# A change to a kernel

A Trainium2 kernel in raw Bass. Each change is traced through the code before it is run; then its result is given, and at the end why.

## The inputs

From the reference program:

~~~python
D_MODEL = 2048
BATCH = 1
SEQ = 512
DEPTH = 1
DEC_BATCH = 8
DEC_SEQ = 8
PAST_LEN = 4096
PAGE_SIZE = 128
HEAD_DIM = 128
N_Q_HEADS = 8
N_KV_HEADS = 2
ATTN_W = N_Q_HEADS * HEAD_DIM
KV_W = N_KV_HEADS * HEAD_DIM
LRU_W = D_MODEL // 2
N_LRU_BLOCKS = 8
LRU_BLOCK = LRU_W // N_LRU_BLOCKS
CONV_W = 4
LRU_C = 8.0
MIX_W = ATTN_W + LRU_W
IN_W = ATTN_W + 2 * KV_W + 2 * LRU_W
D_FF = 4 * D_MODEL
WINDOW = 128
ATTN_BLOCK = WINDOW
N_BUCKETS = 32
MAX_DISTANCE = 128
N_META = 16
EPS = 1e-6
kernel_name = "hymba_griffin_swa_sink_hybrid_step"
_drawn_inputs = setup_inputs
def setup_inputs(seed: int = 0) -> dict:
    key = jax.random.key(seed)
    ks = jax.random.split(key, 32)
    f32 = jnp.float32
    def nrm(k, shape, scale):
        return jax.random.normal(k, shape, f32) * scale
    kv_buf = min(WINDOW, PAST_LEN)
    u = jax.random.uniform(ks[15], (DEPTH, LRU_W), f32, 0.9, 0.999)
    a0 = u ** (1.0 / LRU_C)
    lru_lambda = jnp.log(a0) - jnp.log1p(-a0)
    return {
        "x_prompt": nrm(ks[0], (BATCH, SEQ, D_MODEL), 1.0),
        "x_sample": nrm(ks[1], (DEC_BATCH, DEC_SEQ, D_MODEL), 1.0),
        "cache_k_win": nrm(ks[2], (DEPTH, DEC_BATCH, kv_buf, N_KV_HEADS, HEAD_DIM), 1.0),
        "cache_v_win": nrm(ks[3], (DEPTH, DEC_BATCH, kv_buf, N_KV_HEADS, HEAD_DIM), 1.0),
        "state_conv": nrm(ks[4], (DEPTH, DEC_BATCH, CONV_W - 1, LRU_W), 1.0),
        "state_lru": nrm(ks[5], (DEPTH, DEC_BATCH, LRU_W), 0.5),
        "meta_tokens": nrm(ks[6], (N_META, D_MODEL), 1.0),
        "norm_mix_g": 1.0 + nrm(ks[7], (DEPTH, D_MODEL), 0.02),
        "w_in": nrm(ks[8], (DEPTH, D_MODEL, IN_W), D_MODEL ** -0.5),
        "conv_w": nrm(ks[9], (DEPTH, CONV_W, LRU_W), CONV_W ** -0.5),
        "conv_b": nrm(ks[10], (DEPTH, LRU_W), 0.01),
        "w_gate_a": nrm(ks[11], (DEPTH, N_LRU_BLOCKS, LRU_BLOCK, LRU_BLOCK), LRU_BLOCK ** -0.5),
        "b_gate_a": nrm(ks[12], (DEPTH, LRU_W), 0.01),
        "w_gate_x": nrm(ks[13], (DEPTH, N_LRU_BLOCKS, LRU_BLOCK, LRU_BLOCK), LRU_BLOCK ** -0.5),
        "b_gate_x": nrm(ks[14], (DEPTH, LRU_W), 0.01),
        "lru_lambda": lru_lambda,
        "attn_sinks": nrm(ks[16], (DEPTH, N_Q_HEADS), 1.0),
        "rel_bias": nrm(ks[17], (N_BUCKETS, N_Q_HEADS), 0.5),
        "attn_out_g": 1.0 + nrm(ks[18], (DEPTH, ATTN_W), 0.02),
        "rec_out_g": 1.0 + nrm(ks[19], (DEPTH, LRU_W), 0.02),
        "w_out": nrm(ks[20], (DEPTH, MIX_W, D_MODEL), MIX_W ** -0.5),
        "norm_mlp_g": 1.0 + nrm(ks[21], (DEPTH, D_MODEL), 0.02),
        "w_up": nrm(ks[22], (DEPTH, D_MODEL, D_FF), D_MODEL ** -0.5),
        "w_down": nrm(ks[23], (DEPTH, D_FF, D_MODEL), D_FF ** -0.5),
        "final_norm_g": 1.0 + nrm(ks[24], (D_MODEL,), 0.02),
    }
def setup_inputs(seed=0):
    import zlib
    import numpy as np
    out = dict(_drawn_inputs(seed))
    spreads = {}
    factors = {'b_gate_a': 24.069,
     'b_gate_x': 8.0,
     'attn_sinks': 8.0,
     'attn_out_g': 72.186,
     'rec_out_g': 68.452,
     'norm_mlp_g': 13.315,
     'final_norm_g': 22.616}
    for name, (base, spread) in spreads.items():
        noise = np.random.default_rng([zlib.crc32(name.encode()), seed]).standard_normal(out[name].shape)
        drawn = base * np.exp(spread * noise) if base else spread * noise
        out[name] = __import__('jax').numpy.asarray(drawn.astype(out[name].dtype))
    for name, factor in factors.items():
        out[name] = (out[name] * factor).astype(out[name].dtype)
    return out
~~~

## The kernel

This version passes the check below. Parts that the changes do not touch are left out, as marked.

~~~python
from contextlib import ExitStack
import numpy as np
import concourse.bass as bass
from concourse import mybir
F32 = mybir.dt.float32
F32R = mybir.dt.float32r
ALU = mybir.AluOpType
ACT = mybir.ActivationFunctionType
AX = mybir.AxisListType
P = 128
D_MODEL = 2048
SEQ = 512
# ... lines 13 to 48 left out
SLABS = SLABS_IN + SLABS_OUT
G_OUT = 2 * NB + HEADS + 2 * KV
G_MLP = G_OUT + 2 * KT
X_POOL = 4
NORM_X, NORM_ALL = (0, T), (META, TA)
NORM_HALF = [(0, HA), (HA, HA)]
SCALE = 128 ** -0.5
MASKED = -1e30
GY = 384
GELU_C = float(np.sqrt(2.0 / np.pi))
GELU_K = 0.044715 ** 0.5
_COLS = [("g_mix", KT), ("conv_w", CONV_W * NB), ("conv_b", NB), ("b_a", NB), ("b_x", NB), ("lam", NB),
         ("g_att", HEADS), ("g_rec", NB), ("g_mlp", KT), ("g_fin", KT), ("sink_p", HEADS), ("sink_s", KV),
         ("h0", NB * DEC_B * HIST), ("hist", (NB + 1) * DEC_B * HIST)]
COL = {}
_at = 0
for _n, _w in _COLS:
    COL[_n] = (_at, _w)
    _at += _w
NPAR = _at
UNITS = [("prompt", i, g) for g in range(KV) for i in range(SEQ // P)] + [("sample", i, g) for g in range(KV) for i in range(2)]
NU = len(UNITS)
NU_PROMPT = SEQ // P * KV
UP = D_FF // (2 * P)
DEPTH = KT // 2
DOWN = UP + DEPTH - 1
TILES2 = UP + DOWN
QSLOTS = DEPTH + 1
HW = HA
CW = 4 * HW
def window(v):
    if v < UP:
        return list(range(DEPTH))
    t = v - UP
    return list(range(max(0, t - DEPTH + 1), min(t + 1, UP)))
UP_SLOT = [8, 0, 1, 5, 2, 3, 4, 6]
EARLY = 4
TURN = 4
def quad_at(v, j):
# ... lines 88 to 93 stand in the diff
W_FREED = [5, 6, 7, 3]
W_AT = [0]
for _v in range(TILES2):
    W_AT.append(W_AT[-1] + 4 * P * P * len(window(_v)))
EVACS = [7 if _v < UP or _v >= 2 * UP - 1 else 6 for _v in range(TILES2)]
EV = [sum(EVACS[:_v]) for _v in range(TILES2 + 1)]
HOMES = 11
HOME = []
for _v in range(TILES2):
    _t = _v - UP
    if 1 <= _t <= 3:
        HOME.append(1 + _t)
    elif _t > UP:
        HOME.append(5 + _t - UP - 1)
    else:
        HOME.append(_v % 2)
def stores_before(v):
    return sum(HOME[w] == HOME[v] for w in range(min(v, 2 * UP - 1)))
def loads_upto(v):
    return sum(HOME[w] == HOME[v] for w in range(UP, v + 1))
def norm_blocks(cols):
    c0, width = cols
    n = width // P
    return [c0 + t * P for t in range(n)] + [c0 + width - P], width - n * P
def keys_of(i):
    if i == 0:
        return 0, META + P, [(0, META, 0), (1, P, META)]
    return META + (i - 1) * P, 2 * P, [(i, P, 0), (i + 1, P, P)]
class Steps:
    def __init__(self, eng, sem):
        self.eng, self.sem, self.base, self.k = eng, sem, 0, 0
    def loop(self, base):
        self.base, self.k = base, 0
    def wait(self):
        self.eng.wait_ge(self.sem, self.base + self.k)
    def __call__(self, ins):
        self.k += 1
        ins.then_inc(self.sem, 1)
        self.wait()
def hymba_layer(nc, weights, x_t, params, consts, rel_bias, onehot, gy_mask, w_gates, cache_kt, cache_v,
                cache_k_rows, cache_v_rows, w_mlp, y_t, kv_t, conv_o, lru_o, keep_k, keep_v):
# ... lines 135 to 140 stand in the diff
    top = [base]
    def region(size):
        at = top[0]
        top[0] = at + (size + 31) // 32 * 32
        return at
    def sb(name, shape, dt, offset):
        return nc.alloc_sbuf_tensor_at(name, [P] + shape, dt, offset=offset)
    def small(name, shape, dt=F32):
        return sb(name, shape, dt, region(4 * int(np.prod(shape))))
    QUAD = 2 * 7 * HW * 4
    CB = CW * 4
    quads_at = region(QSLOTS * QUAD)
    stage_at = region(4 * CB)
    sums_at = region(CB)
    blocks_at = region(6 * SLAB * 4)
    t2_at = region(SLAB * 4)
    pairs_at = region(3 * 2 * SLAB * 4)
    reg_a = quads_at
    reg_low = reg_a + 2 * KT * TILE
    reg_x = quads_at + 5 * QUAD
    reg_h = quads_at + (QSLOTS - 1) * QUAD
    xact = sb("xact", [2, 2, KT // 2, T], F32R, reg_a)
    def act_tile(lo, k):
        return xact[:, k // 8, lo, k % 8, :]
    ring_at = blocks_at + 3 * SLAB * 4
    w_raw = sb("w_raw", [RAW, SLAB], F32, ring_at)
    ring_at += RAW * SLAB * 4
    w_hi = [sb(f"w_hi{i}", [SLAB_K, P], F32R, ring_at + SLAB * 4 * o) for i, o in enumerate((2, 1, 5, 6))]
    w_lo = [sb(f"w_lo{i}", [SLAB_K, P], F32R, ring_at + SLAB * 4 * o) for i, o in enumerate((3, 4, 0, 7))]
    par = small("par", [NPAR])
    con = small("con", [2, P])
    rb = small("rb", [T])
    nrm = small("nrm", [4, 5])
    nrm_b = small("nrm_b", [4, 5])
    assert top[0] <= nc.sbuf_usable_end, top[0] - nc.sbuf_usable_end
    quad = sb("quad", [QSLOTS, 2, 7, HW], F32R, quads_at)
# ... lines 177 to 182 stand in the diff
    w_pair = sb("w_pair", [3, 2, SLAB_K, P], F32R, pairs_at)
    ramp = sb("ramp", [3, 4, HW], F32, quads_at + 6 * QUAD)
    fin = sb("fin", [3, 4, HW], F32, quads_at + 3 * QUAD)
    fin_b = sb("fin_b", [3, 4, HW], F32, quads_at + 4 * QUAD)
    fin_sq = sb("fin_sq", [4, HW], F32, stage_at + 2 * CB)
    fin_acc = sb("fin_acc", [4, HW], F32, stage_at + 3 * CB)
    fin_diag = sb("fin_diag", [2, HW], F32, quads_at + 5 * QUAD)
    fin_rb = sb("fin_rb", [2, HW], F32, quads_at + 5 * QUAD + 2 * HW * 4)
    def home(v):
        b = HOME[v]
        if b < 2:
            return stage[:, b, :, :]
        if b < 5:
            return ramp[:, b - 2, :, :]
        return fin[:, b - 5, :, :] if b < 8 else fin_b[:, b - 8, :, :]
    top[0] = reg_low
    gate_w = small("gate_w", [2, P])
    conv_out = small("conv_out", [NB, 9, HIST])
    lru_out = small("lru_out", [NB, 1 + DEC_B])
    stat = small("stat", [3, 6, GQ])
    mlp_b = small("mlp_b", [T])
    assert top[0] <= reg_x
    top[0] = reg_x + KT * TILE
    acc = small("acc", [T])
    sq = small("sq", [2, T])
    sp2 = small("sp2", [NB])
    spt = small("spt", [4, NB])
    half_b = small("half_b", [2, NB])
    mlp_a = small("mlp_a", [T])
    assert top[0] <= reg_h
    diag = mlp_b
    rn_rec, rn_att = mlp_a, mlp_b
    ident, ones = con[:, 0, :], con[:, 1, :]
    x_raw = sb("x_raw", [KT, T], F32, reg_x)
    h_res = sb("h_res", [KT, TA], F32, reg_x)
    xp = sb("xp", [CONV_IN], F32, reg_x)
    LB = (CONV_IN * 4 + 31) // 32 * 32
    xc = sb("xc", [LT], F32, reg_x + LB)
    t_a = sb("t_a", [LT], F32, reg_x + 2 * LB)
# ... lines 222 to 248 left out
    def sem(name):
        return ctx.enter_context(nc.semaphore(name))
# ... lines 251 to 293 left out
    sqrt_ready = sem("sqrt_ready")
    rec_ready = sem("rec_ready")
    rec_squared = sem("rec_squared")
    rec_added = sem("rec_added")
    rec_scaled = sem("rec_scaled")
    vt_ready = sem("vt_ready")
    v_copied = sem("v_copied")
    qs_ready = sem("qs_ready")
    s_ready = sem("s_ready")
    negmax_ready = sem("negmax_ready")
    exp_ready = sem("exp_ready")
    probs_ready = sem("probs_ready")
    pt_ready = sem("pt_ready")
    pt_copied = sem("pt_copied")
    o_ready = sem("o_ready")
    o_copied = sem("o_copied")
    o_added = sem("o_added")
    h_half = sem("h_half")
    h_ready = sem("h_ready")
    h_squared = sem("h_squared")
    h_added = sem("h_added")
    e21_ready = sem("e21_ready")
    h_stored = sem("h_stored")
    blk_landed = [sem(f"blk_landed{i}") for i in range(6)]
    wh_ready = sem("wh_ready")
    wl_ready = sem("wl_ready")
    w_summed = sem("w_summed")
    prod_done = sem("prod_done")
    evac = sem("evac")
    s1_ready = sem("s1_ready")
    n5_ready = sem("n5_ready")
    seeded = sem("seeded")
    relu_ready = sem("relu_ready")
    hid_squared = sem("hid_squared")
    home_stored = [sem(f"home_stored{i}") for i in range(2 + 3)]
    base_landed = [sem(f"base_landed{i}") for i in range(HOMES)]
    a21_ready = sem("a21_ready")
    u_ready = sem("u_ready")
    hid_landed = sem("hid_landed")
# ... lines 333 to 338 stand in the diff
    fin_added = sem("fin_added")
    fin_scaled = sem("fin_scaled")
    fin_rb_ready = sem("fin_rb_ready")
    y_ready = sem("y_ready")
    y_pool_ready = sem("y_pool_ready")
    stored = sem("stored")
    dve_step = sem("dve_step")
    act_step = sem("act_step")
    pool_step = sem("pool_step")
    def col(name, i=0, n=1):
        a = COL[name][0]
        return par[:, a + i:a + i + n]
    def dcol(name, i):
        return par[:, bass.ds(i + COL[name][0], 1)]
    def acc_pair(b, width=HA):
        return ps[:, 2 * b:2 * b + 2, 0:width]
    def live(buf, k=None):
        return halves(buf[:, META:T] if k is None else buf[:, k, META:T])
    def live_at(flat, k):
        return flat[:, bass.ds(k * T + META, TA)]
    def sample(buf, at):
        return buf[:, at:at + DEC_B * SEQ_S].rearrange("p (b t) -> p b t", b=DEC_B)
    rec_f = rec[:, :, :].rearrange("p k t -> p (k t)")
    kv_f = kv[:, :, :].rearrange("p k t -> p (k t)")
    q_f = q[:, :, :].rearrange("p k t -> p (k t)")
    h_f = h_res[:, :, :].rearrange("p k t -> p (k t)")
    conv_f = conv_out[:, :, :, :].rearrange("p n s t -> p (n s t)")
    lru_f = lru_out[:, :, :].rearrange("p n s -> p (n s)")
    def halves(ap):
        return ap.rearrange("p (h n) -> p h n", h=2)
    def h_tile(m):
        return h_f[:, bass.ds(m * TA, TA)] if not isinstance(m, int) else h_res[:, m, :]
    def w_block(v, b):
        return blk[:, (4 * v + b) % 6, 0:len(window(v)) * P]
    def w_operand(v, i):
        flat = w_t2[:, 0:len(window(v)) * P] if i == 3 else w_block(v, [0, 3, 3, None, 0, 1, 2][i])
        return flat.rearrange("p (k n) -> p k n", n=P)
    def w_half(v, i, lo):
        return w_pair[:, (7 * v + i) % 3, lo, 0:len(window(v)), :]
    def quad_src(n):
        return quad_in[:, (n % 2 if n < DEPTH else 1), :, :]
# ... lines 380 to 385 stand in the diff
            return DEPTH
        if UP <= v < 2 * UP - 1:
            return DEPTH + v - UP + 1
        return None
    def diff_formed(v):
        if v == UP - 1:
            return DEPTH + 1
        return None if v == UP else quad_formed(v)
    def blk_wait(eng, v, b):
        eng.wait_ge(blk_landed[(4 * v + b) % 6], 16 * ((4 * v + b) // 6 + 1))
    block = ctx.enter_context(nc.Block())
    @block.sync
    def _(sp):
        def raw_load(i, slot, wait):
            if wait:
                sp.wait_ge(hi_ready, i * RAW + (slot - 1))
                sp.wait_ge(lo_ready, i * RAW + (slot - 1))
            sp.dma_start(w_raw[:, slot, :], weights_v[i, slot]).then_inc(raw_landed[slot], 16)
        weights_v = weights.rearrange("(i j) p n -> i j p n", j=RAW)
        x_v = x_t.rearrange("(k p) t -> p k t", p=P)
        def x_load(i):
            sp.dma_start(x_raw[:, 2 * i:2 * i + 2, :], x_v[:, 2 * i:2 * i + 2, :]).then_inc(x_landed[i], 16)
        sp.dma_start(par[:, :], params).then_inc(par_landed, 16)
        raw_load(0, 0, False)
        x_load(0)
        raw_load(0, 1, False)
        for i in range(1, 5):
            x_load(i)
        sp.dma_start(con[:, :, :], consts).then_inc(con_landed, 16)
        sp.dma_start(oneh[0:BUCKETS, :], onehot).then_inc(rel_landed, 16)
        sp.dma_start(relb[0:BUCKETS, :], rel_bias).then_inc(rel_landed, 16)
        sp.dma_start(gym[0:HEADS, :], gy_mask).then_inc(rel_landed, 16)
        raw_load(1, 0, True)
        x_load(5)
        raw_load(1, 1, True)
        x_load(6)
        x_load(7)
        sp.dma_start(gate_w[:, :, :], w_gates[0]).then_inc(gate_landed, 16)
        with sp.Fori(2, SLABS // RAW) as i:
            for j in range(RAW):
                raw_load(i, j, True)
        def w_load(v, b):
            if v >= TILES2:
                return
            g = 4 * v + b
            if g >= 6:
                vo, bo = divmod(g - 6, 4)
                sp.wait_ge(wl_ready, 7 * vo + W_FREED[bo])
            elif g == 3:
                sp.wait_ge(hi_ready, SLABS)
                sp.wait_ge(lo_ready, SLABS)
            elif g == 5:
                sp.wait_ge(slab_used, SLABS)
            n = P * P * len(window(v))
            at = W_AT[v] + b * n
            sp.dma_start(w_block(v, b), w_mlp[at:at + n].rearrange("(p n) -> p n", p=P)).then_inc(blk_landed[g % 6], 16)
        def home_flat(v):
            return home(v).rearrange("p b n -> p (b n)")
        def store_hid(v):
            sp.wait_ge(hid_squared, v + 1)
            sp.dma_start(hid_dram[v], home_flat(v)).then_inc(home_stored[HOME[v]], 16)
        def store_sum(v):
            sp.wait_ge(evac, EV[v + 1])
            sp.dma_start(h_dram[(v - UP) % DEPTH], home_flat(v)).then_inc(home_stored[HOME[v]], 16)
        def base_load(v):
            t = v - UP
            if t < DEPTH:
                sp.wait_ge(h_stored, 48 * DEPTH)
            else:
                sp.wait_ge(home_stored[HOME[v - DEPTH]], 16 * (stores_before(v - DEPTH) + 1))
            if HOME[v] < 2:
                sp.wait_ge(home_stored[HOME[v]], 16 * stores_before(v))
            sp.dma_start(home_flat(v), h_dram[t % DEPTH]).then_inc(base_landed[HOME[v]], 16)
# ... lines 459 to 467 stand in the diff
        w_load(1, 1)
        for v in range(TILES2):
            if v == UP:
                sp.wait_ge(prod_done, 7 * UP)
                for t in (1, 2, 3):
                    base_load(UP + t)
                hid_load(2)
            if v == 2 * UP - 1:
                sp.wait_ge(prod_done, 7 * v)
                for t in (1, 2, 3):
                    base_load(2 * UP + t)
            if v == 2 * UP:
                sp.wait_ge(prod_done, 7 * v)
                for t in (4, 5, 6):
                    base_load(2 * UP + t)
            if UP < v <= 2 * UP - 1:
                store_sum(v - 1)
            if v <= UP:
                w_load(v + 1, 2)
                if v >= 1:
                    store_hid(v - 1)
            if UP - 1 <= v < 2 * UP and HOME[v + 1] < 2:
                base_load(v + 1)
            if v > UP:
                w_load(v + 1, 2)
            w_load(v + 1, 3)
            if v == UP - 14:
                hid_load(0)
            if v == UP - 8:
                hid_load(1)
            if UP < v < 2 * UP - 2:
# ... lines 499 to 504 stand in the diff
        for half in (1, 0):
            for i in range(5):
                sp.wait_ge(y_ready, (1 - half) * 5 + i + 1)
                y_store(half, 3 + i)
                if i in (1, 3, 4):
                    k = (1, 3, 4).index(i)
                    sp.wait_ge(y_pool_ready, (1 - half) * 3 + k + 1)
                    y_store(half, k)
        sp.wait_ge(h_stored, 48 * DEPTH)
        for b in range(2 + 3):
            sp.wait_ge(home_stored[b], 16 * sum(HOME[w] == b for w in range(2 * UP - 1)))
        sp.wait_ge(stored, 16 * (2 + 16 + 3))
    @block.tensor
    def _(pe):
        def products(slot, k, buf, kk, first, last, meta=False):
            c0, width = (0, HALF) if meta else (META, HA)
            wh, wl = w_hi[slot][:, k, :], w_lo[slot][:, k, :]
            for part, (w, lo) in enumerate(((wh, 0), (wh, 1), (wl, 0))):
                for half in range(2):
                    ins = nc.tensor.matmul(ps[:, 2 * buf + half, 0:width], w,
                                           act_tile(lo, kk)[:, c0 + half * width:c0 + (half + 1) * width],
                                           start=first and part == 0, stop=last and part == 2)
            return ins
        def slab(s, slot, buf, k0, first, last, ready=None, meta=False):
            pe.wait_ge(hi_ready, s + 1)
            pe.wait_ge(lo_ready, s + 1)
            for k in range(SLAB_K):
                if ready is not None:
                    ready(k)
                ins = products(slot, k, buf, k0 + k, first and k == 0, last and k == SLAB_K - 1, meta)
            ins.then_inc(slab_used, 1)
        def group(g, s, slot, buf, meta=False):
            pe.wait_ge(group_out, g - 1)
            slab(s, slot, buf, 0, True, False, meta=meta)
            slab(s + 1, slot + 1, buf, 8, False, True, meta=meta)
        def token_sums(*parts, cols=NORM_ALL, bank=7):
            for t, c in enumerate(norm_blocks(cols)[0]):
                for j, part in enumerate(parts):
# ... lines 543 to 627 left out
        def scores(u):
            kind, i, g = UNITS[u]
# ... lines 630 to 632 left out
            if kind == "prompt":
# ... lines 634 to 646 left out
        def turned(u):
            kind, i, g = UNITS[u]
# ... lines 649 to 651 left out
            if kind == "prompt":
# ... lines 653 to 660 left out
        def weighted(u):
            kind, i, g = UNITS[u]
# ... lines 663 to 666 left out
            if kind == "prompt":
# ... lines 668 to 720 left out
        def bank_free(v, i):
# ... lines 722 to 724 left out
            elif v >= UP and i in SEEDED:
                pe.wait_ge(seeded, 4 * (v - UP) + SEEDED.index(i) + 1)
# ... lines 727 to 733 left out
        def product(v, i, quads, opens, closes):
            wh, wl = w_half(v, i, 0), w_half(v, i, 1)
            sow = not (v >= UP and i in SEEDED)
            for j in quads:
                k, slot = j - window(v)[0], quad_at(v, j)
                for step, (w, lo) in enumerate(((wh, 0), (wh, 1), (wl, 0))):
                    ins = nc.tensor.matmul(ps[:, i, 0:HW], w[:, k, :], quad[:, slot, lo, X_OPERAND[i], :],
# ... lines 741 to 744 left out
        def first_unit():
# ... lines 746 to 760 left out
            for i in range(3, 7):
                bank_free(0, i)
                pe.wait_ge(wl_ready, i + 1)
                if i == 3:
                    pe.wait_ge(diff_lo, DEPTH)
# ... lines 766 to 769 left out
        def unit(v):
# ... lines 771 to 775 left out
            for i in range(7):
# ... lines 777 to 780 left out
                if i == 3:
                    pe.wait_ge(diff_lo, newest + 1)
# ... lines 783 to 798 left out
    def _(act):
# ... lines 800 to 824 left out
        act.dma_start(gy_dram.ap(), gy[0:HEADS, :].rearrange("h (o y) -> h o y", o=1).to_broadcast([HEADS, P, GY]))\
# ... lines 826 to 909 left out
        def exps(u):
            kind, i, g = UNITS[u]
            act.wait_ge(negmax_ready, u + 1)
            if kind == "prompt":
# ... lines 914 to 925 left out
        def pt_copy(u):
            kind, i, g = UNITS[u]
# ... lines 928 to 930 left out
            if kind == "prompt" and i > 0:
                nc.scalar.activation(probs_t[:, :, :, :], ps[:, 0:2, :].rearrange("p c (h n) -> p c h n", h=GQ),
                                     ACT.Copy).then_inc(pt_copied, 1)
            elif kind == "prompt":
# ... lines 935 to 941 left out
        def out(u):
            kind, i, g = UNITS[u]
            act.wait_ge(o_ready, u + 1)
            if kind == "prompt":
# ... lines 946 to 990 left out
        def store_h(j):
# ... lines 992 to 995 left out
            act.dma_start(at[:, 3 * HW:CW], part[:, 3, :]).then_inc(h_stored, 16)
        def gain_h(n):
            if n >= 2:
                act.wait_ge(quad_lo, n - 1)
                act.wait_ge(diff_ready, 3 * (n - 1))
            nc.scalar.activation(quad_src(n)[:, 0:4:3, :], halves(h_tile(2 * n)), ACT.Copy,
                                 scale=col("g_mlp", 2 * n)).then_inc(u_ready, 1)
            nc.scalar.activation(quad_src(n)[:, 1:3, :], halves(h_tile(2 * n + 1)), ACT.Copy,
                                 scale=col("g_mlp", 2 * n + 1)).then_inc(u_ready, 1)
        def gain_psum(n):
            act.wait_ge(quad_lo, n)
            act.wait_ge(diff_ready, 3 * n)
            nc.scalar.activation(ps[:, 4, 0:HW], h_tile(2 * n)[:, 0:HW], ACT.Copy, scale=col("g_mlp", 2 * n))\
                .then_inc(u_ready, 1)
            nc.scalar.activation(ps[:, 5:7, 0:HW], halves(h_tile(2 * n + 1)), ACT.Copy, scale=col("g_mlp", 2 * n + 1))\
                .then_inc(u_ready, 1)
        def quad_high(n):
            if n < EARLY:
                act.wait_ge(u_ready, 2 * n + 2)
                if n in (1, 2):
                    act.wait_ge(slab_used, SLABS - TURN)
                if n == 3:
                    act.wait_ge(h_stored, 48 * 4)
                    act.wait_ge(e21_ready, 4)
            elif n < DEPTH:
                act.wait_ge(slab_used, SLABS)
                if n == 4:
                    act.wait_ge(group_out, G_MLP)
                if n == DEPTH - 1:
                    act.wait_ge(h_stored, 48 * DEPTH)
                    act.wait_ge(u_ready, 2 * n + 2)
                    act.wait_ge(diff_ready, 3 * n)
            else:
                act.wait_ge(hid_landed, 16 * (n - DEPTH + 1))
                if n == DEPTH:
                    act.wait_ge(rb_ready, 5)
                else:
                    act.wait_ge(prod_done, 7 * (UP if n <= 2 * DEPTH else UP + n - DEPTH - 1))
            if EARLY <= n < DEPTH:
                nc.scalar.activation(quad[:, quad_slot(n), 0, 0, :], h_tile(2 * n)[:, 0:HW], ACT.Copy,
                                     scale=col("g_mlp", 2 * n))
                nc.scalar.activation(quad[:, quad_slot(n), 0, 1:3, :], halves(h_tile(2 * n + 1)), ACT.Copy,
                                     scale=col("g_mlp", 2 * n + 1)).then_inc(quad_hi, 1)
# ... lines 1039 to 1045 stand in the diff
                return
            o = 7 * v + i
            if o >= 3:
                act.wait_ge(prod_done, o - 2)
            else:
                act.wait_ge(slab_used, SLABS - 3 + [0, 1, 3][i])
            if i in (0, 1, 6):
                blk_wait(act, v, {0: 0, 1: 3, 6: 2}[i])
            else:
                act.wait_ge(w_summed, 4 * v + {4: 1, 3: 2, 2: 3, 5: 4}[i])
            nc.scalar.activation(w_half(v, i, 0), w_operand(v, i), ACT.Copy).then_inc(wh_ready, 1)
        def seed(v, i):
            k = SEEDED.index(i)
            if k == 0:
                act.wait_ge(base_landed[HOME[v]], 16 * loads_upto(v))
            act.wait_ge(evac, EV[v - 1] + {1: 1, 2: 4, 5: 5, 6: EVACS[v - 1]}[i])
            nc.scalar.activation(ps[:, i, 0:HW], home(v)[:, {1: 0, 2: 3, 5: 2, 6: 1}[i], :], ACT.Copy,
                                 scale=1.0 if i in (1, 2) else -1.0).then_inc(seeded, 1)
        def unit(v):
            n = quad_formed(v)
            more = UP <= v + 1 < TILES2
            act.wait_ge(prod_done, 7 * v + 1)
            if v >= 1:
                act.wait_ge(evac, EV[v - 1] + 2)
            nc.scalar.activation(part[:, 0, :], ps[:, 0, 0:HW], ACT.Copy).then_inc(s1_ready, 1)
            w_round(v, 3)
            w_round(v, 4)
            if 1 <= v <= UP:
                act.wait_ge(relu_ready, v)
                nc.scalar.activation(home(v - 1), home(v - 1), ACT.Square).then_inc(hid_squared, 1)
            if n is not None:
                quad_high(n)
            w_round(v, 5)
            w_round(v, 6)
            if n is not None:
                diff_high(n)
            act.wait_ge(prod_done, 7 * v + 5)
            if v >= 1:
                act.wait_ge(evac, EV[v - 1] + 4)
# ... lines 1085 to 1137 left out
        def fin_square(f):
            v = 2 * UP - 1 + f
            act.wait_ge(evac, EV[v + 1])
            if f == 0:
                act.wait_ge(diff_lo, DEPTH + UP)
                nc.scalar.activation(fin_acc[:, :, :], home(v), ACT.Square).then_inc(fin_squared, 1)
            else:
                if f > 1:
                    act.wait_ge(fin_added, f - 1)
                nc.scalar.activation(fin_sq[:, :, :], home(v), ACT.Square).then_inc(fin_squared, 1)
            act.wait_ge(fin_squared, f + 1)
            p = (f - 1) % DEPTH
            nc.scalar.activation(home(v)[:, 0:4:3, :], home(v)[:, 0:4:3, :], ACT.Copy, scale=col("g_fin", 2 * p))\
                .then_inc(fin_scaled, 1)
            nc.scalar.activation(home(v)[:, 1:3, :], home(v)[:, 1:3, :], ACT.Copy, scale=col("g_fin", 2 * p + 1))\
# ... lines 1153 to 1160 left out
        nc.scalar.activation(fin_sq[:, 2:4, :], home(v)[:, 2:4, :], ACT.Square).then_inc(fin_squared, 1)
        act.wait_ge(evac, EV[v + 1])
        nc.scalar.activation(fin_sq[:, 0:2, :], home(v)[:, 0:2, :], ACT.Square).then_inc(fin_squared, 1)
# ... lines 1164 to 1169 left out
    def _(pool):
        step = Steps(pool, pool_step)
        def w_low(s, slot, free=True):
# ... lines 1173 to 1176 left out
            nc.gpsimd.tensor_tensor(w_lo[slot][:, :, :], w_raw[:, slot % RAW, :].rearrange("p (k n) -> p k n", k=SLAB_K),
                                    w_hi[slot][:, :, :].bitcast(F32), ALU.subtract).then_inc(lo_ready, 1)
# ... lines 1179 to 1258 left out
        for u in range(NU):
            if u < NB:
                pool.wait_ge(xhi_ready, KT + u + 1)
                nc.gpsimd.tensor_tensor(act_tile(1, 8 + u)[:, META:T], rec[:, u, META:T], act_tile(0, 8 + u)[:, META:T].bitcast(F32),
                                        ALU.subtract).then_inc(rec_lo_ready, 1)
            kind, i, g = UNITS[u]
            pool.wait_ge(o_copied, u + 1)
            if kind == "prompt":
# ... lines 1267 to 1292 left out
        def diff_low(n):
            pool.wait_ge(diff_hi, n + 1)
            nc.gpsimd.tensor_tensor(quad[:, quad_slot(n), 1, 3:7, :], diff_buf(n), quad[:, quad_slot(n), 0, 3:7, :].bitcast(F32),
                                    ALU.subtract).then_inc(diff_lo, 1)
# ... lines 1297 to 1303 left out
        pool.wait_ge(diff_lo, 1)
# ... lines 1305 to 1319 left out
        for half in (1, 0):
            pool.wait_ge(fin_rb_ready, 2 - half)
            r = fin_rb[:, half:half + 1, :].to_broadcast([P, 2, HW])
            for f in range(3):
                y = home(2 * UP - 1 + f)[:, 2 * half:2 * half + 2, :]
                nc.gpsimd.tensor_tensor(y, y, r, ALU.mult).then_inc(y_pool_ready, 1)
    @block.vector
    def _(dve):
        step = Steps(dve, dve_step)
        v = nc.vector
        def diagonals(n, features, cols=NORM_ALL, bank=7, at=nrm, dst=diag):
# ... lines 1331 to 1343 left out
            step(v.tensor_tensor(dst[:, full:full + rest], ident[:, P - rest:P], r[:, nb - 1:nb].to_broadcast([P, rest]),
                                 ALU.mult))
            v.tensor_tensor(dst[:, 0:full].rearrange("p (b n) -> p b n", n=P),
                            ident.rearrange("p (o n) -> p o n", o=1).to_broadcast([P, nb - 1, P]),
                            r[:, 0:nb - 1].rearrange("p (b o) -> p b o", o=1).to_broadcast([P, nb - 1, P]),
# ... lines 1349 to 1374 left out
        v.tensor_tensor(w_lo[0][:, :, :], w_raw[:, 0, :].rearrange("p (k n) -> p k n", k=SLAB_K),
                        w_hi[0][:, :, :].bitcast(F32), ALU.subtract).then_inc(lo_ready, 1)
        for k in range(KT):
            dve.wait_ge(xhi_ready, k + 1)
            v.scalar_tensor_tensor(act_tile(1, k)[:, :], x_raw[:, k, :], col("g_mix", k), act_tile(0, k)[:, :].bitcast(F32),
                                   ALU.mult, ALU.subtract).then_inc(xlo_ready, 1)
# ... lines 1381 to 1469 left out
        def unit_rows(u):
            kind, i, g = UNITS[u]
            return (keys_of(i)[1], slice(0, GQ)) if kind == "prompt" else (P + TS, slice(0, 1))
        def front(u):
            kind, i, g = UNITS[u]
# ... lines 1475 to 1482 left out
            if kind == "prompt":
# ... lines 1484 to 1495 left out
            v.tensor_tensor(st[:, 2, hs_], sink, st[:, 0, hs_], ALU.subtract).then_inc(negmax_ready, 1)
        def norm(u):
            kind, i, g = UNITS[u]
# ... lines 1499 to 1503 left out
            if kind == "prompt":
                p = probs[u % 3][:, :, 0:nk]
                r = st[:, 5, :].rearrange("p (h o) -> p h o", o=1).to_broadcast([P, GQ, nk])
# ... lines 1507 to 1511 left out
        for u in range(NU + 1):
            if u == 2:
                dve.wait_ge(slab_used, SLABS_IN)
                v.tensor_tensor(live(q, HEADS - 1), acc_pair(1), live(rb), ALU.mult).then_inc(group_out, 1)
            if u < NU:
                front(u)
            if 1 <= u <= NU:
                norm(u - 1)
        for k in range(HEADS):
            dve.wait_ge(xhi_ready, KT + NB + k + 1)
            v.scalar_tensor_tensor(act_tile(1, k)[:, META:T], q[:, k, META:T], col("g_att", k), act_tile(0, k)[:, META:T].bitcast(F32),
                                   ALU.mult, ALU.subtract).then_inc(xlo_ready, 1)
        def add_half(i, buf, tile, rn, done):
            dve.wait_ge(slab_used, i + (S_OUT + 1))
            v.tensor_tensor(live(half_out), acc_pair(buf), live(rn), ALU.mult).then_inc(group_out, 1)
            dve.wait_ge(group_out, i + (G_OUT + 1))
            v.tensor_tensor(tile, tile, half_out[:, META:T], ALU.add).then_inc(done, 1)
        def base_sum(j):
            if not isinstance(j, int) or j > 0:
                dve.wait_ge(h_stored, j * 48)
            dve.wait_ge(h_ready, j * 2 + 2)
            v.tensor_tensor(part[:, 3, :], h_f[:, bass.ds(j * 2 * TA + HW, HW)], h_f[:, bass.ds(j * 2 * TA + TA + HW, HW)],
                            ALU.add).then_inc(e21_ready, 1)
        def quad_wait(n):
            if n < DEPTH:
                dve.wait_ge(u_ready, 2 * n + 2)
            else:
                dve.wait_ge(hid_landed, 16 * (n - DEPTH + 1))
        def quad_diff(n):
            turned = EARLY <= n < DEPTH
            if turned:
                v.tensor_scalar(part[:, n % 2, :], h_tile(2 * n)[:, HW:TA], col("g_mlp", 2 * n), None, ALU.mult)\
                    .then_inc(a21_ready, 1)
                dve.wait_ge(a21_ready, n - EARLY + 1)
            quad_wait(n)
            if n >= 1:
                dve.wait_ge(diff_lo, n - 1 if EARLY < n < DEPTH else n)
            d = diff_buf(n)
            a11, a12, a1122 = (ps[:, 4, 0:HW], ps[:, 5, 0:HW], ps[:, 4:7:2, 0:HW]) if turned else \
# ... lines 1551 to 1559 stand in the diff
            x = ps[:, 4:7, 0:HW] if EARLY <= n < DEPTH else quad_src(n)[:, 0:3, :]
            v.tensor_tensor(quad[:, quad_slot(n), 1, 0:3, :], x, quad[:, quad_slot(n), 0, 0:3, :].bitcast(F32), ALU.subtract)\
                .then_inc(quad_lo, 1)
        def diff_low(n):
            dve.wait_ge(diff_hi, n + 1)
            v.tensor_tensor(quad[:, quad_slot(n), 1, 3:7, :], diff[:, :, :],
                            quad[:, quad_slot(n), 0, 3:7, :].bitcast(F32), ALU.subtract).then_inc(diff_lo, 1)
        def w_rest(u, i):
            if u >= TILES2:
                return
            dve.wait_ge(wh_ready, 7 * u + i + 1)
            v.tensor_tensor(w_half(u, i, 1), w_operand(u, i), w_half(u, i, 0).bitcast(F32), ALU.subtract).then_inc(wl_ready, 1)
        def w_sum(u, k):
            if u >= TILES2:
                return
            dst, a, b, waits = [(w_block(u, 0), w_block(u, 0), w_block(u, 1), 1),
                                (w_t2[:, 0:len(window(u)) * P], w_block(u, 0), w_block(u, 2), 2),
                                (w_block(u, 3), w_t2[:, 0:len(window(u)) * P], w_block(u, 3), None),
                                (w_block(u, 1), w_block(u, 1), w_block(u, 2), None)][k]
            if waits is not None:
                blk_wait(dve, u, waits)
            if u == 0 and k == 1:
                dve.wait_ge(slab_used, SLABS - 2)
            if k in (0, 2):
                dve.wait_ge(wl_ready, 7 * u + 1 + k // 2)
# ... lines 1585 to 1590 stand in the diff
            for h in range(2):
                ch, r = c[:, 2 * h:2 * h + 2, :], rb[:, META + h * HW:META + (h + 1) * HW]
                ins = v.scalar_tensor_tensor(ch, ch, 0.0, r.rearrange("p (o n) -> p o n", o=1).to_broadcast([P, 2, HW]),
                                             ALU.max, ALU.mult)
            ins.then_inc(relu_ready, 1)
        def rb_half(h):
            dve.wait_ge(spread_ready, 4 + h)
            v.tensor_copy(rb[:, META + h * HW:META + (h + 1) * HW], ps[:, 7, 0:HW]).then_inc(rb_ready, 1)
        def unit(u):
            c = home(u)
            n, d = quad_formed(u), diff_formed(u)
            bank = [ps[:, i, 0:HW] for i in range(7)]
# ... lines 1603 to 1612 stand in the diff
            w_rest(u, 4)
            if n is not None:
                quad_low(n)
            w_rest(u, 5)
            dve.wait_ge(prod_done, 7 * u + 4)
            v.tensor_tensor(part[:, 2, :], bank[3], part[:, 0, :], ALU.add).then_inc(evac, 1)
            w_rest(u, 6)
            if n is not None:
                diff_low(n)
            if u == 0:
                rb_half(0)
            dve.wait_ge(n5_ready, u + 1)
# ... lines 1625 to 1630 stand in the diff
            dve.wait_ge(evac, EV[u] + 3)
            v.tensor_tensor(c[:, 2, :], part[:, 3, :], bank[5], ALU.subtract).then_inc(evac, 1)
            w_sum(u + 1, 1)
            w_rest(u + 1, 1)
            if EVACS[u] == 7:
                dve.wait_ge(evac, EV[u] + 5)
                v.tensor_tensor(c[:, 3, :], c[:, 3, :], c[:, 2, :], ALU.subtract).then_inc(evac, 1)
            if u == 0:
                rb_half(1)
            dve.wait_ge(prod_done, 7 * u + 7)
            v.tensor_tensor(c[:, 1, :], part[:, 3, :], bank[6], ALU.subtract).then_inc(evac, 1)
            w_sum(u + 1, 2)
            w_rest(u + 1, 2)
            w_sum(u + 1, 3)
        dve.wait_ge(rec_lo_ready, NB)
        dve.wait_ge(h_landed[0], 16)
        add_half(0, 0, h_tile(0), rn_rec, h_half)
        rsqrt(2, LRU_W, rn_att)
        dve.wait_ge(h_half, 1)
        add_half(1, 1, h_tile(1), rn_rec, h_half)
        for b in range(2):
            dve.wait_ge(h_half, 2)
            if b == 1:
                dve.wait_ge(h_ready, 1)
            add_half(2 + b, b, h_tile(b), rn_att, h_ready)
        for i in range(1, 4):
            dve.wait_ge(h_landed[i], 16)
        def add_tile(m, i):
            dve.wait_ge(h_ready, m)
            add_half(i, 0, h_tile(m), rn_rec, h_half)
            dve.wait_ge(h_half, m + 1)
            add_half(i + 1, 1, h_tile(m), rn_att, h_ready)
        base_sum(0)
        quad_diff(0)
        quad_low(0)
        diff_low(0)
        with dve.Fori(1, KT // 2 - TURN // 2) as j:
            for b in range(2):
                add_tile(j * 2 + b, j * 4 + 2 * b)
# ... lines 1670 to 1712 left out
        for half in (1, 0):
# ... lines 1714 to 1716 left out
            for f in range(3, 8):
                y = home(2 * UP - 1 + f)
                if f < 7:
                    yh = y[:, 2 * half:2 * half + 2, :]
                    v.tensor_tensor(yh, yh, r.to_broadcast([P, 2, HW]), ALU.mult).then_inc(y_ready, 1)
# ... lines 1722 to 1738 left out
def kernel(x_prompt, x_sample, cache_k_win, cache_v_win, state_conv, state_lru, meta_tokens, norm_mix_g, w_in, conv_w,
# ... lines 1740 to 1812 left out
    args = [nc.dram_tensor(n, arrays[n].shape, F32, kind="ExternalInput").ap() for n in _IN]
    args += [nc.dram_tensor(n, s, F32, kind="ExternalOutput").ap() for n, s in _OUT]
# ... lines 1815 to 1832 left out
~~~

## The check

Each version is built for the chip and then run in the instruction-level simulator with its race detector on. The run must end, and the outputs must be finite and agree with the reference within bounds. A version can fail by a data race, a semaphore race, a deadlock, NaN or inf, wrong values, a read of memory that it has not written, or a refusal by the build. The simulator fills memory that was never written with NaN and refuses most reads of bytes that still belong to an earlier tile.

## Change 1, to the kernel above

~~~diff
--- before.py
+++ after.py
@@ -88,6 +88,9 @@
     return UP_SLOT[j] if v < UP else (DEPTH - 1 + j) % QSLOTS
 def quad_number(v, j):
     return j if v < UP else DEPTH + j
+SUMMED = range(1, DEPTH + 1)
+def diffs_before(n):
+    return 3 * (n - sum(DEPTH + j < n for j in SUMMED))
 FIN_BANKS = [(3, 1), (7, 5)]
 X_OPERAND = [0, 1, 2, 5, 4, 3, 6]
 SEEDED = [1, 2, 5, 6]
@@ -135,6 +138,7 @@
     ctx = ExitStack()
     gy_dram = nc.dram_tensor("gy_dram", [HEADS, P, GY], F32, kind="Internal")
     hid_dram = nc.dram_tensor("hid_dram", [UP, P, CW], F32, kind="Internal").ap()
+    hid_s = nc.dram_tensor("hid_s", [len(SUMMED), P, CW], F32, kind="Internal").ap()
     h_dram = nc.dram_tensor("h_dram", [DEPTH, P, CW], F32, kind="Internal").ap()
     base = (nc.sbuf_base + 31) // 32 * 32
     TILE = T * 4
@@ -177,6 +181,7 @@
     stage = sb("stage", [2, 4, HW], F32, stage_at)
     quad_in = sb("quad_in", [2, 4, HW], F32, stage_at + CB)
     diff = sb("diff", [4, HW], F32, stage_at + 3 * CB)
+    diff_b = sb("diff_b", [4, HW], F32, quads_at + 5 * QUAD)
     part = sb("part", [4, HW], F32, sums_at)
     blk = sb("blk", [6, SLAB], F32, blocks_at)
     w_t2 = sb("w_t2", [SLAB], F32, t2_at)
@@ -333,6 +338,9 @@
     quad_hi = sem("quad_hi")
     quad_lo = sem("quad_lo")
     diff_ready = sem("diff_ready")
+    s_summed = sem("s_summed")
+    s_stored = sem("s_stored")
+    s_landed = sem("s_landed")
     diff_hi = sem("diff_hi")
     diff_lo = sem("diff_lo")
     fin_squared = sem("fin_squared")
@@ -380,6 +388,8 @@
     def quad_slot(n):
         return UP_SLOT[n] if n < DEPTH else (n - 1) % QSLOTS
     def diff_buf(n):
+        if n - DEPTH in (2, 4, 6):
+            return diff_b[:, :, :]
         return quad_in[:, 0, :, :] if EARLY < n < DEPTH and n % 2 else diff[:, :, :]
     def quad_formed(v):
         if v == UP - 12:
@@ -459,9 +469,18 @@
         def hid_load(j):
             n = DEPTH + j
             sp.wait_ge(quad_lo, n)
-            sp.wait_ge(diff_ready, 3 * n)
+            if j - 1 not in SUMMED:
+                sp.wait_ge(diff_ready, diffs_before(n))
             sp.wait_ge(home_stored[HOME[j]], 16 * (stores_before(j) + 1))
-            sp.dma_start(quad_src(n).rearrange("p b n -> p (b n)"), hid_dram[j]).then_inc(hid_landed, 16)
+            if j not in SUMMED:
+                sp.dma_start(quad_src(n).rearrange("p b n -> p (b n)"), hid_dram[j]).then_inc(hid_landed, 16)
+                return
+            sp.dma_start(quad_src(n)[:, 0:3, :].rearrange("p b n -> p (b n)"), hid_dram[j, :, 0:3 * HW]).then_inc(hid_landed, 16)
+            if j != 2:
+                sp.wait_ge(diff_lo, n if j in (1, 8) else n - 1)
+            k = SUMMED.index(j)
+            sp.wait_ge(s_stored, 16 * (k + 1))
+            sp.dma_start(diff_buf(n).rearrange("p b n -> p (b n)"), hid_s[k]).then_inc(s_landed, 16)
         for b in range(4):
             w_load(0, b)
         w_load(1, 0)
@@ -499,6 +518,10 @@
                 hid_load(v - UP + 2)
             w_load(v + 2, 0)
             w_load(v + 2, 1)
+            if v - 1 in SUMMED:
+                k = SUMMED.index(v - 1)
+                sp.wait_ge(s_summed, 3 * k + 3)
+                sp.dma_start(hid_s[k], diff[:, :, :].rearrange("p b n -> p (b n)")).then_inc(s_stored, 16)
         def y_store(half, f):
             b = 2 * half
             sp.dma_start(y_t[(f - 1) % DEPTH, :, b:b + 2, :], home(2 * UP - 1 + f)[:, b:b + 2, :]).then_inc(stored, 16)
@@ -1039,7 +1062,10 @@
                 return
             nc.scalar.activation(quad[:, quad_slot(n), 0, 0:3, :], quad_src(n)[:, 0:3, :], ACT.Copy).then_inc(quad_hi, 1)
         def diff_high(n):
-            act.wait_ge(diff_ready, 3 * n + 3)
+            if n - DEPTH in SUMMED:
+                act.wait_ge(s_landed, 16 * (n - DEPTH))
+            else:
+                act.wait_ge(diff_ready, diffs_before(n + 1))
             nc.scalar.activation(quad[:, quad_slot(n), 0, 3:7, :], diff_buf(n), ACT.Copy).then_inc(diff_hi, 1)
         def w_round(v, i):
             if v >= TILES2:
@@ -1551,9 +1577,9 @@
                 (quad_src(n)[:, 0, :], quad_src(n)[:, 1, :], quad_src(n)[:, 0:3:2, :])
             a21 = part[:, n % 2:n % 2 + 1, :] if turned else quad_src(n)[:, 3:4, :]
             v.tensor_tensor(d[:, 0:2, :], a1122, a21.to_broadcast([P, 2, HW]), ALU.subtract).then_inc(diff_ready, 1)
-            dve.wait_ge(diff_ready, 3 * n + 1)
+            dve.wait_ge(diff_ready, diffs_before(n) + 1)
             v.scalar_tensor_tensor(d[:, 2, :], d[:, 1, :], -1.0, a11, ALU.mult, ALU.subtract).then_inc(diff_ready, 1)
-            dve.wait_ge(diff_ready, 3 * n + 2)
+            dve.wait_ge(diff_ready, diffs_before(n) + 2)
             v.scalar_tensor_tensor(d[:, 3, :], a12, -1.0, d[:, 2, :], ALU.mult, ALU.subtract).then_inc(diff_ready, 1)
         def quad_low(n):
             dve.wait_ge(quad_hi, n + 1)
@@ -1585,6 +1611,20 @@
             if k in (1, 2):
                 dve.wait_ge(w_summed, 4 * u + k)
             v.tensor_tensor(dst, a, b, ALU.add).then_inc(w_summed, 1)
+        def hid_sums(j):
+            k = SUMMED.index(j)
+            dve.wait_ge(hid_squared, j + 1)
+            if k:
+                dve.wait_ge(s_stored, 16 * k)
+            else:
+                dve.wait_ge(diff_lo, DEPTH)
+            c = home(j)
+            v.tensor_tensor(diff[:, 0:2, :], c[:, 0:3:2, :], c[:, 3:4, :].to_broadcast([P, 2, HW]), ALU.subtract)\
+                .then_inc(s_summed, 1)
+            dve.wait_ge(s_summed, 3 * k + 1)
+            v.scalar_tensor_tensor(diff[:, 2, :], diff[:, 1, :], -1.0, c[:, 0, :], ALU.mult, ALU.subtract).then_inc(s_summed, 1)
+            dve.wait_ge(s_summed, 3 * k + 2)
+            v.scalar_tensor_tensor(diff[:, 3, :], c[:, 1, :], -1.0, diff[:, 2, :], ALU.mult, ALU.subtract).then_inc(s_summed, 1)
         def relu(u):
             dve.wait_ge(evac, EV[u + 1])
             c = home(u)
@@ -1603,10 +1643,12 @@
             w_rest(u, 3)
             if 1 <= u <= UP:
                 relu(u - 1)
-            if d is not None:
+            if d is not None and d - DEPTH not in SUMMED:
                 quad_diff(d)
             dve.wait_ge(prod_done, 7 * u + 2)
             dve.wait_ge(s1_ready, u + 1)
+            if u - 2 in SUMMED:
+                dve.wait_ge(s_summed, 3 * (u - 2))
             if u < UP and u >= 2:
                 dve.wait_ge(home_stored[HOME[u]], 16 * stores_before(u))
             v.tensor_tensor(c[:, 0, :], bank[1], part[:, 0, :], ALU.add).then_inc(evac, 1)
@@ -1625,6 +1667,8 @@
             dve.wait_ge(evac, EV[u] + 2)
             v.tensor_tensor(part[:, 3, :], part[:, 1, :], part[:, 2, :], ALU.subtract).then_inc(evac, 1)
             v.tensor_tensor(c[:, 3, :], bank[2], part[:, 1, :], ALU.add).then_inc(evac, 1)
+            if u - 1 in SUMMED:
+                hid_sums(u - 1)
             w_rest(u + 1, 0)
             w_sum(u + 1, 0)
             dve.wait_ge(prod_done, 7 * u + 6)
~~~

### Trace

1. The diff, hunk by hunk.
   - `SUMMED = range(1, 9)` and `diffs_before(n)` are new.
   - `hid_s` is new DRAM, [8, P, CW].
   - `diff_b` is new SBUF, [4, HW] at `quads_at + 5 * QUAD`.
   - Semaphores `s_summed`, `s_stored` and `s_landed` are new.
   - `diff_buf(n)` gives `diff_b` for n = 10, 12, 14.
   - `hid_load` loads three blocks to `quad_src` and four sums to `diff_buf(n)` for j in 1..8.
   - SP stores `diff` to `hid_s[k]`.
   - `diff_high` waits on `s_landed` for these n, and the counts in `quad_diff` change.
   - `hid_sums(j)` is new on DVE.
   - `unit` skips `quad_diff` for summed quads, adds an `s_summed` wait and calls `hid_sums(u - 1)`.

2. Constants. UP = 32, DEPTH = 8, QSLOTS = 9 and TILES2 = 71. With 576 live tokens HW is 288, so CW is 1152 and QUAD is 2*7*288*4 = 16128 bytes. `diff_b` takes 4608 bytes inside slot 5. No region is added, so space does not grow.

3. Counts of `diff_ready`. `diffs_before(8)` = 24 and `diffs_before(9)` = 27. For n = 17, 3*(17-8) = 27, which is the value after quad 8. `diff_high(17)` waits for `diffs_before(18)` = 30. The counts agree with the skipped calls.

4. `hid_sums`. In DVE unit 2, j = 1 and k = 0: it waits `hid_squared` 2 and `diff_lo` 8, then writes `diff`. Can ACT reach the square? It comes after `w_round(2, 3)` and `w_round(2, 4)`, whose `w_summed` counts come from DVE unit 1, so there is no cycle. In unit 3, k = 1 and the wait is `s_stored` 16. The last is unit 9, k = 7, which waits 112. The home buffer is rewritten in unit j + 2 after `s_summed` 3*j, which equals 3k+3. The operands are SBUF fp32 on the Vector engine and are legal. The three formulas match `quad_diff`: blocks 0 and 2 less block 3, then the two negated forms.

5. Stores of the sums. SP at v = 9 waits `s_summed` 24 and stores `diff` to `hid_s[7]`. The next writer of `diff` is `quad_diff(8)` in unit 20. Its waits are `hid_landed` 16 and `diff_lo` 8, neither of which is the store's completion at `s_stored` 128. A later DMA of the same queue, `hid_load(0)`, has landed by then. The Trainium skill's DMA page says that a later descriptor's completion on one engine's queue implies that an earlier one has finished reading. This could protect the read on the chip, but no semaphore expresses it. This remains a possible data race in the detector's eyes.

6. Slot 5 and `diff_b`. Up quad 3 sits in slot 5 and is read until unit 31. `hid_load(2)` follows `sp.wait_ge(prod_done, 7 * UP)`, so the first load is ordered. Quad 15 has slot (15-1)%9 = 5. `quad_high(15)` runs in ACT unit 38 after `w_round(38, 3)`, which waits for `w_sum(38, 1)`. DVE issues that sum after `diff_low(14)` in unit 37, and the Vector queue is strict FIFO. That reuse closes.

7. Who reads the loaded sums? ACT's `diff_high(n)` reads `diff_buf(n)`, which is `diff_b` for n = 10. The remainder is formed by `diff_low(n)`. There are two such functions. The Pool one reads `diff_buf(n)`. The one in the vector block reads a fixed buffer:
   `v.tensor_tensor(quad[:, quad_slot(n), 1, 3:7, :], diff[:, :, :], ...)`.
   DVE's `unit(u)` calls this local one: `if n is not None: diff_low(n)`. The diff does not touch it. Before the change `diff_buf(n)` was `diff` for all n >= DEPTH, so the fixed name was right; now it is not.

8. Unit 33 by hand. n = `quad_formed(33)` = 8 + 33 - 32 + 1 = 10. ACT waits `s_landed` 32 and copies `diff_b` into the high half of quad 10, slot 0, blocks 3 to 6. DVE waits `diff_hi` 11 and reads `diff`, which last held the sums for n = 9, and subtracts quad 10's high half from it. The low half becomes the difference of two unrelated sums, so the values are wrong for n = 10, and likewise for 12 and 14.

9. Is that read of `diff` ordered with its next writer? SP at v = 33 runs `hid_load(3)`, n = 11. It waits `quad_lo` 11, met by `quad_low(10)` in unit 33; `home_stored`; `diff_lo` n - 1 = 10, met by `diff_low(9)` in unit 32; and `s_stored` 48. It then issues `sp.dma_start(diff_buf(11)..., hid_s[2])`, whose destination is `diff`. `diff_low(10)` comes after `quad_low(10)` on DVE and signals only `diff_lo` 11, for which this load does not wait. The read and the DMA write are free to overlap inside one unit. In the other direction, DVE waits only `diff_hi` 11, which needs `s_landed` 32 and not the third load by design. Nothing orders the pair. The same happens at n = 12 with load 5 and at n = 14 with load 7.

10. `s_landed`. Load j = 1 is issued at v = 24 after `diff_lo` 9. Load j = 2 at v = 32 waits `quad_lo` 10, which does not need `s_landed` 16. Load j = 3 waits `diff_lo` 10, which implies the first landing but not the second. Load j = 4 waits `quad_lo` 12 and `diff_lo` 11, neither of which needs the third landing, so two loads on one semaphore can be outstanding, and the wait in `diff_high` can be filled partly by the later one. The Trainium skill's DMA page warns of exactly this with two DMAs sharing a semaphore. It is a second ordering fault.

11. Hang check. `hid_load(8)` at v = 38 waits `diff_lo` 16, raised in unit 38. SP has already issued the loads for tile 39, and unit 38 needs none of what follows, so no cycle is seen.

12. Weighing. The stale operand in `diff_low` gives wrong sums on every schedule, but in the same unit its read also meets an unordered DMA write to the same bytes of `diff`, which a race detector should stop on before outputs are compared. Step 5 offers a possible earlier data race, and step 10 a semaphore race. The version should fail, most likely as a data race on `diff`, with the semaphore fault and wrong values as the alternatives.

Verdict before the run: it fails with a data race (chance of passing: 3 in 100).

### Result

The version failed with a data race.

~~~text
RaceCondition: Single-core race (core 0)
READ(diff_67) without proper synchronization with prior op WRITE(diff_67) that updates s_landed to 48, but this READ only waited on s_landed >= 32. The prior op is SDMA packets on HWDGE queue of SP (qSPDynamicHW) engines 0,1,2,3,4,5,6,7,8,9,10,11,12,13,14,15 (#293 on engine 0).
Prior Instruction I-560 :  SP DMACopy wait:S[s_stored]>=48 out=[dt.float32@diff_67_set:[[1152, 128], [1, 1152]]] in=[dt.float32@hid_s_set+294912:[[1152, 128], [1, 1152]]] queue=qSPDynamicHW mode=Copy oob_is_err=True cce_op=AluOpType.bypass single_packet=False ant_dge_precooked=True  update:S[s_landed]+=16
Current Instruction I-22027 : DVE TensorTensor wait:S[diff_hi]>=11 out=[dt.float32r@quad_64_set+2880:[[36288, 128], [1, 1152]]] in=[dt.float32@diff_67_set:[[1152, 128], [1, 1152]], dt.float32@quad_64_set+864:[[36288, 128], [1, 1152]]] op=AluOpType.subtract  update:S[diff_lo]++1
~~~

## Trying a fix

Steps 7 to 9 found it: `diff_low(10)`, waiting `diff_hi` 11, reads `diff` (`diff_67`) while load `j = 3`, after `s_stored` 48, raises `s_landed` to 48. The reader must use `diff_buf(n)`. Step 10's shared `s_landed` needs one semaphore per parity of `j`.

~~~diff
--- before.py
+++ after.py
@@ -341,5 +341,5 @@
     s_summed = sem("s_summed")
     s_stored = sem("s_stored")
-    s_landed = sem("s_landed")
+    s_landed = [sem(f"s_landed{i}") for i in range(2)]
     diff_hi = sem("diff_hi")
     diff_lo = sem("diff_lo")
@@ -481,5 +481,5 @@
             k = SUMMED.index(j)
             sp.wait_ge(s_stored, 16 * (k + 1))
-            sp.dma_start(diff_buf(n).rearrange("p b n -> p (b n)"), hid_s[k]).then_inc(s_landed, 16)
+            sp.dma_start(diff_buf(n).rearrange("p b n -> p (b n)"), hid_s[k]).then_inc(s_landed[j % 2], 16)
         for b in range(4):
             w_load(0, b)
@@ -1064,5 +1064,5 @@
         def diff_high(n):
             if n - DEPTH in SUMMED:
-                act.wait_ge(s_landed, 16 * (n - DEPTH))
+                act.wait_ge(s_landed[(n - DEPTH) % 2], 16 * ((n - DEPTH + 1) // 2))
             else:
                 act.wait_ge(diff_ready, diffs_before(n + 1))
@@ -1589,5 +1589,5 @@
         def diff_low(n):
             dve.wait_ge(diff_hi, n + 1)
-            v.tensor_tensor(quad[:, quad_slot(n), 1, 3:7, :], diff[:, :, :],
+            v.tensor_tensor(quad[:, quad_slot(n), 1, 3:7, :], diff_buf(n),
                             quad[:, quad_slot(n), 0, 3:7, :].bitcast(F32), ALU.subtract).then_inc(diff_lo, 1)
         def w_rest(u, i):
~~~

High and low parts now read one buffer. Load `j` follows `diff_low` of load `j - 2`, hence that load's `s_landed` wait, so each parity has one load outstanding; its counts run 16 to 64. One more semaphore is taken. Quad 15 overwrites `diff_b` only after `w_sum(38, 1)`, which follows `diff_low(14)`. Left-out lines and the order of the last `diff` store before `quad_diff(8)` remain risks, though the first run got past unit 20. Passing is likely. Chance of passing: 83 in 100.

The patched version passed the check.

The run confirms that the four edits together build and pass; it was not run on a chip. The patch cures the stale read: the high and low halves of the sums (blocks 3 to 6) of quads 10, 12 and 14 now come from `diff_b`, and no wait for more order was added. It gives up one semaphore and no part of the change. The split of `s_landed` was not tested without the other edit, so its need rests on the code.

## Why change 1 failed

The remainder must read the buffer that the load filled; this comes from the code and the message. Before the change `diff_buf(n)` was `diff` for all n from `DEPTH` on, and DVE alone wrote it, in `quad_diff(n)` after its wait for `diff_lo` n, so the fixed name was safe. A chip would be harmed, because the low half is formed from another quad's sums whichever way the timing falls.

The trace in hindsight. The forecast was right. Step 9 decided it, and steps 7 and 8 had found the stale name behind it.

Step 10's second fault is real by the code and the Trainium skill's DMA page, although no run reported it. Loads 3 and 4 show it: load 4 waits `quad_lo` 12 and `diff_lo` 11, and neither needs the sums of load 3 to have landed. The patched version does not have it: a load waits, through `diff_lo`, for the remainder of the load two before it, so one counter never has two loads in flight.

The order that step 5 doubts is unchanged in the patched version, and the checker accepts it. Step 5 is wrong that no semaphore expresses it: `quad_diff(8)` waits `hid_landed` 16, which `hid_load(0)` raises. `hid_load(0)` follows the store on the same queue, and within one ring a later packet's write comes after an earlier packet's read. With both transfers split alike over 128 partitions, that supports the order on a chip; it was not run there. Step 8's wrong values were not run to a comparison.

To carry over. When a change makes a buffer-choosing helper return a new buffer for some indices, check every reader of the old buffer, including same-named functions on other engines that spell the buffer out. Then check that loads which can be in flight together do not share one semaphore, unless each wait on it is for the full count of all of them.
